# A change to a kernel

A Trainium2 kernel in raw Bass. Each change is traced through the code before it is run; then its result is given, and at the end why.

## The inputs

From the reference program:

~~~python
D_MODEL = 2048
BATCH = 1
SEQ = 256
DEPTH = 1
CHUNK = 64
RET_WIDTH = D_MODEL // 2
ATT_WIDTH = D_MODEL - RET_WIDTH
RET_HEADS = 8
ATT_HEADS = 8
RET_HEAD_DIM = RET_WIDTH // RET_HEADS
ATT_HEAD_DIM = ATT_WIDTH // ATT_HEADS
MIX_WIDTH = RET_WIDTH + ATT_WIDTH
IN_WIDTH = 4 * RET_WIDTH + 3 * ATT_WIDTH
LEFT_CHUNKS = 8
BAND = (LEFT_CHUNKS + 1) * CHUNK
REL_CLIP = 128
REL_SIZE = (CHUNK - 1) + REL_CLIP + 1
D_FF = 4 * D_MODEL
ROPE_BASE = 10000.0
EPS = 1e-6
GN_EPS = 1e-5
kernel_name = "hymba_retention_chunkattn_sqrelu_block"
_drawn_inputs = setup_inputs
def setup_inputs(seed: int = 0) -> dict:
    key = jax.random.key(seed)
    ks = jax.random.split(key, 12)
    f32 = jnp.float32
    nrm = lambda k, shape, scale: jax.random.normal(k, shape, f32) * scale
    return {
        "x": jax.random.normal(ks[0], (BATCH, SEQ, D_MODEL), f32),
        "norm1_g": 1.0 + nrm(ks[1], (DEPTH, D_MODEL), 0.05),
        "w_in": nrm(ks[2], (DEPTH, D_MODEL, IN_WIDTH), D_MODEL ** -0.5),
        "ret_norm_g": 1.0 + nrm(ks[3], (DEPTH, RET_WIDTH), 0.05),
        "q_norm_g": 1.0 + nrm(ks[4], (DEPTH, ATT_HEAD_DIM), 0.05),
        "k_norm_g": 1.0 + nrm(ks[5], (DEPTH, ATT_HEAD_DIM), 0.05),
        "rel_bias": nrm(ks[6], (DEPTH, ATT_HEADS, REL_SIZE), 0.2),
        "w_out": nrm(ks[7], (DEPTH, MIX_WIDTH, D_MODEL), MIX_WIDTH ** -0.5),
        "norm2_g": 1.0 + nrm(ks[8], (DEPTH, D_MODEL), 0.05),
        "w_ff1": nrm(ks[9], (DEPTH, D_MODEL, D_FF), D_MODEL ** -0.5),
        "w_ff2": nrm(ks[10], (DEPTH, D_FF, D_MODEL), D_FF ** -0.5),
    }
def setup_inputs(seed=0):
    import zlib
    import numpy as np
    out = dict(_drawn_inputs(seed))
    spreads = {}
    factors = {'ret_norm_g': 2.876, 'q_norm_g': 8.0, 'k_norm_g': 8.0, 'rel_bias': 3.01}
    for name, (base, spread) in spreads.items():
        noise = np.random.default_rng([zlib.crc32(name.encode()), seed]).standard_normal(out[name].shape)
        drawn = base * np.exp(spread * noise) if base else spread * noise
        out[name] = __import__('jax').numpy.asarray(drawn.astype(out[name].dtype))
    for name, factor in factors.items():
        out[name] = (out[name] * factor).astype(out[name].dtype)
    return out
~~~

## The kernel

This version passes the check below. Parts that the changes do not touch are left out, as marked.

~~~python
from contextlib import ExitStack
import numpy as np
import concourse.bass as bass
from concourse import mybir
P = 128
D_MODEL, SEQ, CHUNK = 2048, 256, 64
HEADS, HD = 8, 128
D_FF = 4 * D_MODEL
REL_CLIP = 128
EPS, GN_EPS = 1e-6, 1e-5
ROPE_BASE = 10000.0
MT = SEQ // P
KT = D_MODEL // P
N_ATT, N_RET, N = 3 * HD, 4 * HD, 512
SLAB_KT = 4
SLABS = KT // SLAB_KT
PIECES = 8
PIECE_KT = KT // PIECES
SLOTS = 4
AHEAD = 2
OUT_GROUPS = D_MODEL // N
# ... lines 22 to 29 stand in the diff
SCORE_COLS = SEQ + P
G_LAST = G_OUT + OUT_GROUPS - 2
RING = 3
RAW = 5
FORMS = 11
A11, A12, A22, S1, S2N, S3N, S4, REST = 0, 1, 2, 3, 4, 5, 6, 7
PAIRS = 4 * FF_ROUNDS
SLAB_ORDER = []
for _p in range(PAIRS + 1):
    SLAB_ORDER += [(_p - 1, "Z1")] + ([(_p - 1, "Q2")] if _p > 0 else []) + ([(_p, "Q1")] if _p < PAIRS else [])
    SLAB_ORDER += [(_p - 1, "Z2")] + ([(_p - 1, "P4")] if _p > 0 else []) + ([(_p, "P5")] if _p < PAIRS else [])
    SLAB_ORDER += [(_p - 1, "H1")] + ([(_p, "P6")] if _p < PAIRS else []) + [(_p - 1, "H2")]
    SLAB_ORDER += [(_p, "P7"), (_p, "P3")] if _p < PAIRS else []
SLAB_NO = {owner_step: s for s, owner_step in enumerate(SLAB_ORDER)}
# ... lines 44 to 46 left out
def hybrid_block(nc, x, x_cols, w_att, w_ret, w_out, w_up, w_down, gains, rel_windows, rope_cos, rope_sin, decay, out):
    f32, f32r = mybir.dt.float32, mybir.dt.float32r
    ALU, ACT, AX = mybir.AluOpType, mybir.ActivationFunctionType, mybir.AxisListType
    with ExitStack() as ctx:
# ... lines 51 to 63 left out
        w_hi = at("w_hi", 104, [P, RING * SLAB_KT * N], f32r)
        w_lo = at("w_lo", 128, [P, RING * SLAB_KT * N], f32r)
        raw = at("raw", 152, [P, RAW, SLAB_KT * N])
# ... lines 67 to 130 left out
        xc = [at(f"xc{b}", (200, 48, 52, 56)[b], [P, SLAB_KT * SEQ])[:] for b in range(SLABS)]
        acc = [[ctx.enter_context(nc.psum_tensor(f"acc{p}{m}", [P, N], f32)) for m in range(MT)] for p in range(2)]
        bankA, bankB, bankC, bankD = [ctx.enter_context(nc.psum_tensor(f"bank{b}", [P, N], f32)) for b in "ABCD"]
# ... lines 134 to 136 left out
        xc_in = [sem(f"xc_in{q}") for q in range(PIECES)]
# ... lines 138 to 141 left out
        xc_hi = sem("xc_hi")
        xc_lo = sem("xc_lo")
# ... lines 144 to 147 left out
        piece_used = sem("piece_used")
        m0_done = sem("m0_done")
        acc_read_act = sem("acc_read_act")
# ... lines 151 to 211 left out
        y_set = sem("y_set")
        z_set = sem("z_set")
        w_set = sem("w_set")
        s_blk_ok = sem("s_blk_ok")
# ... lines 216 to 247 left out
        def piece(buffer, q, first, last):
            start = q % SLOTS * PIECE_KT * N
            return buffer[:, start + first:start + last]
# ... lines 251 to 259 left out
        def sources(p):
            order = [(p - 1, "Z1")]
# ... lines 262 to 265 left out
            order.append((p - 1, "Z2"))
            if p < PAIRS:
                order += [(p, "b"), (p, "d")]
            return order + [(p - 1, "H1"), (p - 1, "H2")]
        LAST_READ = {"a": "P4", "b": "P7", "d": "P3", "e": "Q2"}
        READ_AT = {"Q1": "a", "P5": "a", "P6": "a", "P4": "a", "P7": "b", "P3": "d", "Q2": "e"}
        def ret_banks(u):
            return (bankA, bankB) if u % 2 else (bankC, bankD)
        def raw_plan():
            free = {4: (-5, 0), 0: (-4, 2), 1: (-3, 4), 2: (-2, 6), 3: (-1, 8)}
            uses = {r: 0 for r in range(RAW)}
            plan = {}
            for p in range(PAIRS + 1):
                for owner, name in sources(p):
                    r = min(free, key=lambda r: free[r][0])
                    uses[r] += 1
                    plan[owner, name] = (r, 16 * uses[r], free[r])
                    free[r] = (slab_no(owner, LAST_READ.get(name, name)), None)
            return plan
# ... lines 285 to 298 stand in the diff
                    plan[i, name] = (r, 16 * uses[r], free[r])
                    free[r] = in_slab(i, LAST_READ.get(name, name))
            return plan, free
        IN_PLAN, IN_FREE = in_plan()
# ... lines 303 to 309 stand in the diff
            if p < 0:
                return 1, ("Z1", "Z2", "H1", "H2").index(name)
            first, second = (3, 2) if kind(p) == "D" else (2, 3)
            return {"a": (0, 0), "b": (1, 0), "e": (0, 1), "d": (1, 1), "Z1": (1, first), "Z2": (1, second),
                    "H1": (0, first), "H2": (0, second)}[name]
        def raw_of(s):
            p, step = SLAB_ORDER[s]
            return PLAN[p, READ_AT.get(step, step)]
        def ring(s):
            return slice((s + 2) % RING * SLAB_KT * N, ((s + 2) % RING + 1) * SLAB_KT * N)
        def up_block(u, n):
            return 8 * (u // 4) + 4 * (u % 4) + n
        def added(p):
# ... lines 323 to 330 left out
        X_FORMS = {"Q1": 1, "P5": 3, "P6": 6, "P7": 6, "P3": 7, "Z1": 9, "Z2": 11}
        D_FORMS = {"Q1": 3, "P5": 4, "P6": 5, "P7": 6, "P3": 7, "Z1": 9, "Z2": 11}
        block = ctx.enter_context(nc.Block())
        @block.sync
        def _(sp):
            def load_slab(g, s, src, n):
# ... lines 337 to 340 left out
                sp.dma_start(raw[:, s, 0:SLAB_KT * n], src).then_inc(slab_in[s], 16)
            def load_group(g, table, index, n):
                for s in range(SLABS):
                    load_slab(g, s, table[bass.ds(index * (SLABS * P) + s * P, P), :], n)
            def load_in(i, name):
                r, _, after = IN_PLAN[i, name]
                if after >= 0:
                    sp.wait_ge(lo_done, 2 * after + 2)
                if name[0] in "IJ":
                    row, table, n = ((2 * i + (name[0] == "J")) * SLABS + int(name[1])) * P, w_att, N_ATT
                else:
                    c, k = {"a": (0, 0), "b": (1, 0), "e": (0, 1), "d": (1, 1), "Z1": (1, 2), "Z2": (1, 3),
                            "H1": (0, 2), "H2": (0, 3)}[name]
                    row, table, n = ((2 * i + c) * SLABS + k) * P, w_ret, N_RET
                sp.dma_start(raw[:, r, 0:SLAB_KT * n], table[row:row + P, :]).then_inc(in_raw[r], 16)
# ... lines 356 to 358 left out
                sp.dma_start(dec[:, u % 2, :], decay[:, RET_ORDER[u], :]).then_inc(decay_in[u % 2], 16)
            half_x, half_w = PIECE_KT * SEQ, PIECE_KT * N_ATT
            x_pieces = x_cols.rearrange("p k t -> p (k t)")
            for q in range(PIECES):
                s, o = q // 2, q % 2
                sp.dma_start(xc[s][:, o * half_x:(o + 1) * half_x],
                             x_pieces[:, q * half_x:(q + 1) * half_x]).then_inc(xc_in[q], 16)
                if s > 0:
                    sp.dma_start(raw[:, s, o * half_w:(o + 1) * half_w],
                                 w_att[s * P:(s + 1) * P, o * half_w:(o + 1) * half_w]).then_inc(
                                     slab_in[s] if o else half_in[s], 16)
            x_rows = x.rearrange("b (m p) d -> p (b m) d", p=P)
            for c in range(OUT_GROUPS):
# ... lines 372 to 387 stand in the diff
                    load_in(i, name)
                    if name == "J1":
                        load_decay(2 * i)
                    elif name == "Z1":
                        load_decay(2 * i + 1)
            load_group(G_OUT, w_out, 0, N)
            sp.wait_ge(piece_used, in_first(BLOCKS - 1, "P3") + 2)
            for c in range(OUT_GROUPS):
                sp.dma_start(xs[:, :, c * N:(c + 1) * N], x_rows[:, :, c * N:(c + 1) * N]).then_inc(x_in[c], 16)
            for c in range(1, OUT_GROUPS - 1):
                load_group(G_OUT + c, w_out, c, N)
            for p in range(PAIRS + 1):
                for owner, name in sources(p):
                    table, first = weights(owner)
# ... lines 402 to 407 left out
                    row = ((first + c) * SLABS + k) * P
# ... lines 409 to 415 left out
            for half in range(2):
                first = (OUT_GROUPS - 2) * N + half * (N // 2)
                sp.wait_ge(acc_read_dve, added(PAIRS - 1) + 4 + half)
                sp.dma_start(out_rows[:, 1, first:first + N // 2], xs[:, 1, first:first + N // 2]).then_inc(stored, 16)
            sp.wait_ge(stored, (4 * MT + 1) * 16)
        @block.gpsimd
        def _(pool):
# ... lines 423 to 429 left out
            nc.gpsimd.tensor_tensor(rstd1[:], me[:], neg_half[:, 0:MT], ALU.pow).then_inc(rstd1_ok, 1)
            pool.wait_ge(bias_in, 16)
            nc.gpsimd.memset(bias[0:CHUNK, :, P + CHUNK:2 * P], -1e30).then_inc(mask_ok, 1)
            def att_power(h):
                pool.wait_ge(a_ms_ok, h + 1)
                nc.gpsimd.tensor_tensor(a_rs[:], a_ms[:], neg_half[:], ALU.pow).then_inc(a_rs_ok, 1)
            def ret_power(u):
                pool.wait_ge(r_ve_ok, u + 1)
                nc.gpsimd.tensor_tensor(r_rs[:], r_ve[:], neg_half[:, 0:MT], ALU.pow).then_inc(r_rs_ok, 1)
            def add_ret(i, into, c, k, done, count):
                row = ((2 * i + c) * SLABS + k) * P
                nc.gpsimd.dma_start(raw[:, IN_PLAN[i, into][0], :], w_ret[row:row + P, :],
                                    accum_op=ALU.add).then_inc(done, 16)
# ... lines 443 to 451 stand in the diff
                ret_power(2 * i)
            ret_power(HEADS - 1)
            def add_slabs(p):
                table, first = weights(p)
                pool.wait_ge(summed, 2 * p + 1)
                row = ((first + 1) * SLABS + 1) * P
                nc.gpsimd.dma_start(raw[:, PLAN[p, "b"][0], :], table[row:row + P, :],
                                    accum_op=ALU.add).then_inc(b_summed, 16)
                pool.wait_ge(slab_lo, slab_no(p, "P6") + 1)
                row = (first * SLABS + 1) * P
                nc.gpsimd.dma_start(raw[:, PLAN[p, "a"][0], :], table[row:row + P, :],
                                    accum_op=ALU.add).then_inc(e_summed, 16)
            add_slabs(0)
# ... lines 465 to 469 left out
        def _(pe):
            def group(g, par, hi, lo, order, n, acc_free, work):
                for j in range(PIECES):
# ... lines 473 to 486 left out
                    for m in range(MT):
                        for t in range(PIECE_KT):
                            k = order[PIECE_KT * j + t]
                            last = j == PIECES - 1 and t == PIECE_KT - 1
                            mm = nc.tensor.matmul(acc[par][m][:, 0:n], hi[:, k, tile_cols(m)],
                                                  piece(w_lo, j, t * n, (t + 1) * n), start=False, stop=last)
                        if j == PIECES - 1 and m == 0:
                            mm.then_inc(m0_done, 1)
                    mm.then_inc(piece_used, 1)
# ... lines 496 to 526 left out
            def ret_T(u):
                pe.wait_ge(r_qk_ok, u + 1)
                first, second = ret_banks(u)
                for m in range(MT):
                    nc.tensor.transpose(first[:, tile_cols(m)], r_qk[:, m, 0:HD], ident[:])
# ... lines 532 to 548 left out
            def ret_ZT(u):
# ... lines 550 to 553 left out
            def stationary(step, m, t):
                if step in ("P5", "P6", "P7", "P3"):
                    f = ("P5", "P6", "P7", "P3").index(step)
                    return sf_hi[:, f, tile_cols(t)], sf_lo[:, f, tile_cols(t)]
                if step in ("Q1", "Q2", "P4"):
                    k, m = SLAB_KT * (step != "Q1") + t, int(step == "P4")
                else:
                    k = SLAB_KT * (int(step[1]) + (step[0] in "ZH")) + t
                return hT_hi[:, k, tile_cols(m)], hT_lo[:, k, tile_cols(m)]
            def in_banks(step):
                pairs = {"I": (bZ, bW), "J": (bH, bY), "Z": (bZ, bW), "H": (bH, bY)}
                if step[0] in pairs:
                    return list(zip(pairs[step[0]], range(MT)))
                return [({"Q1": bX, "P6": bX, "P7": bX, "P5": bF, "P3": bZ, "Q2": bH, "P4": bY}[step], None)]
            def in_free(i, step, m):
                if step == "I0" and i:
                    pe.wait_ge(acc_read_act, 8 * i - 3 + m)
                elif step == "J0" and i:
                    pe.wait_ge(acc_read_act, 8 * i - 1 + m)
                elif step == "Q1" and i:
                    pe.wait_ge(r_mix_lo, 2 * i - 1)
                elif step == "P5":
# ... lines 576 to 578 left out
                elif step == "P6":
                    pe.wait_ge(sf_lo_ok, 2)
                    pe.wait_ge(q1_kept, i + 1)
                elif step == "P7":
                    pe.wait_ge(sf_lo_ok, 3)
                    pe.wait_ge(z_set, i + 1)
                elif step == "P3":
                    pe.wait_ge(sf_lo_ok, 4)
                elif step == "Z1" and m == 1:
                    pe.wait_ge(w_set, i + 1)
                elif step == "Q2":
                    pe.wait_ge(h_set, i + 1)
                elif step == "P4":
                    pe.wait_ge(y_set, i + 1)
            def in_piece(q):
                i, step, half = in_step(q)
                n, banks = in_cols(step), in_banks(step)
                tiles = [2 * half, 2 * half + 1]
                pe.wait_ge(hi_done, q + 1)
                if i == 0 and step[0] == "I":
                    pe.wait_ge(xc_hi, q + 1)
                for bank, m in banks:
                    if half == 0:
                        in_free(i, step, m)
                    for t in tiles:
                        fresh = step in ("I0", "J0", "Q1", "P5") and t == 0
                        wide = N if fresh else n
                        start = (t - 2 * half) * n
                        nc.tensor.matmul(bank[:, 0:wide], stationary(step, m, t)[0], piece(w_hi, q, start, start + wide),
                                         start=fresh, stop=False, skip_group_check=True)
                if i == 0 and step[0] == "I":
                    pe.wait_ge(xc_lo, q + 1)
                for bank, m in banks:
                    for t in tiles:
                        start = (t - 2 * half) * n
# ... lines 614 to 616 left out
                for bank, m in banks:
                    for t in tiles:
                        start = (t - 2 * half) * n
                        mm = nc.tensor.matmul(bank[:, 0:n], stationary(step, m, t)[0], piece(w_lo, q, start, start + n),
                                              start=False, stop=t == SLAB_KT - 1, skip_group_check=True)
                    if half and m == 0 and step in ("I3", "J3", "Z2", "H2"):
                        mm.then_inc(m0_done, 1)
                mm.then_inc(piece_used, 1)
            in_order = list(range(KT))
            pe.wait_ge(ident_ok, 1)
            for _ in range(WARM_UP):
                nc.tensor.matmul(bankD[:, 0:P], ident[:], ident[:], start=True, stop=True)
            work = {}
# ... lines 630 to 636 stand in the diff
                at_piece(i, 36, ret_scores, 2 * i)
                at_piece(i, 37, ret_y, 2 * i)
                at_piece(i + 1, 1, ret_ZT, 2 * i)
                late = i == BLOCKS - 1
# ... lines 641 to 647 stand in the diff
                    f()
            work = {j: work.get(8 * G_OUT + j, []) for j in range(PIECES)}
            work[2] = work[2] + [lambda: pe.wait_ge(a_mix_lo, HEADS)]
            work[3] = work[3] + [lambda: pe.wait_ge(r_mix_lo, HEADS - 2)]
            work[6] = work[6] + [lambda: pe.wait_ge(r_mix_lo, HEADS)]
            def x_blocks(c):
                pe.wait_ge(acc_read_dve, 2 * (c + 1))
                for m in range(MT):
                    n = 2 * c + m
                    if n >= 2:
                        pe.wait_ge(x_stage, n - 1)
                    for t in range(SLAB_KT):
                        mm = nc.tensor.transpose(bT[m][:, tile_cols(t)], xs[:, m, c * N + t * P:c * N + (t + 1) * P],
# ... lines 661 to 666 left out
            def product(p, step, form, bank, first=False):
# ... lines 668 to 675 left out
                for t in range(SLAB_KT):
                    cols = slice(t * N, (t + 1) * N)
                    nc.tensor.matmul(bank[:], hi[:, form, tile_cols(t)], wh[:, cols], start=first and t == 0, stop=False,
# ... lines 679 to 682 left out
                for t in range(SLAB_KT):
                    cols = slice(t * N, (t + 1) * N)
                    mm = nc.tensor.matmul(bank[:], hi[:, form, tile_cols(t)], wl[:, cols], start=False,
                                          stop=t == SLAB_KT - 1, skip_group_check=True)
                mm.then_inc(slab_used, 1)
            def last_slab(p, step):
                form = REST + (0 if place(p, step)[1] == 2 else MT)
                s, half = slab_no(p, step), N // 2
                pe.wait_ge(slab_lo, s + 1)
                wh, wl = w_hi[:, ring(s)], w_lo[:, ring(s)]
                for m, bank, first, end in ((0, bH, 0, N), (1, bY, 0, half), (1, bX, half, N)):
                    for t in range(SLAB_KT):
                        cols = slice(t * N + first, t * N + end)
                        fresh = bank is bX and t == 0
                        nc.tensor.matmul(bank[:, first:end], dF_hi[:, form + m, tile_cols(t)], wh[:, cols], start=fresh,
                                         stop=False, skip_group_check=True)
                        nc.tensor.matmul(bank[:, first:end], dF_hi[:, form + m, tile_cols(t)], wl[:, cols], start=False,
                                         stop=False, skip_group_check=True)
                        mm = nc.tensor.matmul(bank[:, first:end], dF_lo[:, form + m, tile_cols(t)], wh[:, cols],
                                              start=False, stop=t == SLAB_KT - 1, skip_group_check=True)
                    mm.then_inc((slab_used if bank is bX else half_used), 1)
            def rest(p, step, banks, closes=False, between=None):
# ... lines 705 to 713 left out
                for m in range(MT):
                    if step == "Z1" and m == 1:
                        pe.wait_ge(w_seed, p + 1)
                    for t in range(SLAB_KT):
# ... lines 718 to 722 left out
                        mm = nc.tensor.matmul(banks[m][:], lo[:, form + m, tile_cols(t)], wh[:, cols], start=False,
                                              stop=t == SLAB_KT - 1, skip_group_check=True)
# ... lines 725 to 729 left out
            def rest_out(step, j):
# ... lines 731 to 733 left out
                for m in range(MT):
# ... lines 735 to 737 left out
                    for t in range(SLAB_KT):
                        k = MIX_ORDER[SLAB_KT * j + t]
# ... lines 740 to 744 left out
                        mm = nc.tensor.matmul(bank[:], zT_lo[:, k, tile_cols(m)], wh[:, cols], start=False,
                                              stop=t == SLAB_KT - 1, skip_group_check=True)
# ... lines 747 to 749 left out
            def hid_blocks(u, second):
                g = u // 4
                for m in range(MT):
# ... lines 753 to 762 left out
                    for t in range(SLAB_KT):
                        mm = nc.tensor.transpose(bT[m][:, tile_cols(t)], hid[:, m, t * P:(t + 1) * P], ident[:])
                    mm.then_inc(hid_tr, 1)
            for p in range(PAIRS + 1):
                prev, live = p - 1, p < PAIRS
                was_up = kind(prev) == "U"
                if prev < 0:
                    rest_out("Z1", 0)
                else:
                    rest(prev, "Z1", (bZ, bW), between=(lambda: hid_blocks(p - 2, 1)) if kind(p - 2) == "U" else None)
                    pe.wait_ge(h_seed, p)
                    product(prev, "Q2", A12, bH)
                if live:
                    product(p, "Q1", A11, bX, first=True)
                if prev < 0:
                    x_blocks(OUT_GROUPS - 2)
                    rest_out("Z2", 1)
                else:
                    rest(prev, "Z2", (bZ, bW), closes=True)
                    pe.wait_ge(y_seed, p)
                    product(prev, "P4", A22, bY)
                if live:
                    if p > 0:
                        pe.wait_ge(p5_ok, p)
                    product(p, "P5", S1, bF, first=True)
                if prev < 0:
                    rest_out("H1", 2)
                else:
                    rest(prev, "H1", (bH, bY))
                if live:
                    pe.wait_ge(q1_ok, p + 1)
                    product(p, "P6", S2N, bX)
                if was_up:
                    hid_blocks(prev, 0)
                if prev < 0:
                    rest_out("H2", 3)
                elif live:
                    rest(prev, "H2", (bH, bY), closes=True)
                else:
                    last_slab(prev, "H2")
                if live:
                    pe.wait_ge(z_seed, p + 1)
                    product(p, "P7", S3N, bX)
                    product(p, "P3", S4, bZ)
# ... lines 807 to 809 left out
        def _(act):
            def hi_piece(g, q, n):
                if q % 2 == 0:
                    act.wait_ge(slab_in[q // 2], 16 * (g - G_OUT) + 32)
                act.wait_ge(piece_used, 8 * g + q + 1 - SLOTS)
# ... lines 815 to 817 left out
            def in_hi(q):
                i, step, half = in_step(q)
                r, loaded, _ = IN_PLAN[i, READ_AT.get(step, step)]
                if i == 0 and step[0] == "I":
                    act.wait_ge(slab_in[q // 2] if half else half_in[q // 2], 16)
                elif half == 0 and step == "P5":
                    act.wait_ge(in_summed, 2 * i + 1)
                elif half == 0 and step == "P6":
                    act.wait_ge(in_summed, 2 * i + 2)
                elif half == 0 and step == "P7":
                    act.wait_ge(in_b, 16 * i + 16)
                elif half == 0 and step == "P4":
                    act.wait_ge(in_e, 16 * i + 16)
                elif half == 0:
                    act.wait_ge(in_raw[r], loaded)
                if q >= SLOTS:
                    act.wait_ge(piece_used, q + 1 - SLOTS)
                n = PIECE_KT * in_cols(step)
                nc.scalar.activation(piece(w_hi, q, 0, n), raw[:, r, half * n:(half + 1) * n], ACT.Copy).then_inc(hi_done, 1)
            def group(g, n, n_next, work):
                for j in range(PIECES):
                    if j + AHEAD < PIECES:
                        hi_piece(g, j + AHEAD, n)
                    elif n_next:
                        hi_piece(g + 1, j + AHEAD - PIECES, n_next)
                    for f in work.get(j, ()):
                        f()
            def evacuate(closing, last, banks, dst, n):
                act.wait_ge(rstd1_ok, 1)
                for m in range(MT):
                    if m == 0:
                        act.wait_ge(m0_done, closing)
                    else:
                        act.wait_ge(piece_used, last + 1)
                    nc.scalar.activation(dst[:, m, :], banks[m][:, 0:n], ACT.Copy,
                                         scale=rstd1[:, m:m + 1]).then_inc(acc_read_act, 1)
            def att_proj(h):
                i, step = h // 2, "IJ"[h % 2] + "3"
                evacuate(4 * i + 1 + h % 2, in_first(i, step) + 1, (bH, bY) if h % 2 else (bZ, bW), ap_, N_ATT)
            def att_squares(h):
# ... lines 858 to 864 left out
            def att_qT(h):
                act.wait_ge(a_T, h + 1)
                nc.scalar.activation(a_qT[:], bankA[:, 0:SEQ], ACT.Copy, scale=gq[:, 0:1]).then_inc(a_qT_ok, 1)
            def att_exp(h):
# ... lines 869 to 872 left out
            def att_pT(h):
                act.wait_ge(a_PT, h + 1)
                nc.scalar.activation(a_pT[:], bankB[:, 0:SCORE_COLS], ACT.Copy).then_inc(a_pT_ok, 1)
            def att_mix(h):
                act.wait_ge(a_pv, h + 1)
                nc.scalar.activation(zT_hi[:, HEADS + h, :], bankA[:, 0:SEQ], ACT.Copy).then_inc(a_mix_hi, 1)
            def ret_proj(u):
                i, step = u // 2, "HZ"[u % 2 == 0] + "2"
                evacuate(4 * i + 3 + u % 2, in_first(i, step) + 1, (bH, bY) if u % 2 else (bZ, bW), rp, N_RET)
# ... lines 882 to 887 left out
            def ret_scale(u):
# ... lines 889 to 893 left out
            def ret_mix(u):
                h = RET_ORDER[u]
                act.wait_ge(r_ZT, u + 1)
                nc.scalar.activation(zT_hi[:, h, :], ret_banks(u)[0][:, 0:SEQ], ACT.Copy,
                                     scale=gv[:, GV_RET + h:GV_RET + h + 1]).then_inc(r_mix_hi, 1)
            def keep_in_q1(i):
                act.wait_ge(piece_used, in_first(i, "Q1") + 2)
                if i:
                    act.wait_ge(h_set, i)
                nc.scalar.activation(in_q1[:], bX[:], ACT.Copy).then_inc(q1_kept, 1)
            def keep_in_p5(i):
                act.wait_ge(piece_used, in_first(i, "P5") + 2)
                if i:
                    act.wait_ge(w_set, i)
                nc.scalar.activation(in_p5[:], bF[:], ACT.Copy).then_inc(p5_kept, 1)
            def set_y(i):
                act.wait_ge(piece_used, in_first(i, "P7") + 2)
                act.wait_ge(acc_read_act, 8 * i + 4)
                nc.scalar.activation(bY[:], bX[:], ACT.Copy).then_inc(y_set, 1)
            def set_h(i):
                act.wait_ge(q1_kept, i + 1)
                act.wait_ge(acc_read_act, 8 * i + 3)
                nc.scalar.activation(bH[:], in_q1[:], ACT.Copy).then_inc(h_set, 1)
            def s_hi(f):
                act.wait_ge(ms_ok, 1)
                act.wait_ge(s_mix_ok, f + 1)
                nc.scalar.activation(sf_hi[:, f, :], s_mix[:, f, :], ACT.Copy).then_inc(sf_hi_ok, 1)
            def x_hi(e):
                act.wait_ge(xc_in[e], 16)
                for k in range(2 * e, 2 * e + 2):
                    ins = nc.scalar.activation(hT_hi[:, k, :], xc[e // 2][:, (k % SLAB_KT) * SEQ:(k % SLAB_KT + 1) * SEQ],
                                               ACT.Copy, scale=gv[:, GV_NORM1 + k:GV_NORM1 + k + 1])
                ins.then_inc(xc_hi, 1)
# ... lines 927 to 937 left out
                if before:
                    act.wait_ge(squared, before)
                nc.scalar.activation(spare, xs[:, m, c * N:(c + 1) * N], ACT.Square, scale=D_MODEL ** -0.5,
                                     accum_out=sums[:, m, c:c + 1]).then_inc(squared, 1)
            def x_squares():
                for c in range(OUT_GROUPS):
                    act.wait_ge(x_in[c], 16)
                    squares(0, c, ss, c)
            work = {}
            def at_piece(i, pos, f, *args):
                work.setdefault(IN_PIECES * i + pos, []).append(lambda: f(*args))
            at_piece(0, PIECES - 1, x_squares)
            for f, pos in enumerate((9, 10, 13, 14)):
# ... lines 951 to 973 stand in the diff
                at_piece(i + 1, 0, ret_proj, u + 1)
# ... lines 975 to 982 stand in the diff
                    x_hi(nxt)
                if nxt < 8 * G_OUT:
                    in_hi(nxt)
                else:
                    hi_piece(G_OUT, nxt - 8 * G_OUT, N)
                if q == PIECES:
                    act.wait_ge(gq_ok, 1)
                for f in work.get(q, ()):
                    f()
            group(G_OUT, N, N, {j: work.get(8 * G_OUT + j, []) for j in range(PIECES)})
            def hi_slab(s):
                if s >= len(SLAB_ORDER):
                    return
                p, step = SLAB_ORDER[s]
                r, loaded, _ = raw_of(s)
                if step == "P5":
                    act.wait_ge(summed, 2 * p + 1)
                elif step == "P6":
                    act.wait_ge(summed, 2 * p + 2)
                elif step == "P7":
                    act.wait_ge(b_summed, 16 * p + 16)
                elif step == "P4":
# ... lines 1005 to 1007 left out
                if s == 1:
                    act.wait_ge(piece_used, 8 * G_LAST + 6)
                elif s == 2:
                    act.wait_ge(piece_used, 8 * G_LAST + 8)
# ... lines 1012 to 1045 left out
            def relu(u, n):
                if n % 2 == 0:
                    act.wait_ge(half_used, 2 * u + 2 + n // 2)
                else:
                    act.wait_ge(slab_used, slab_no(u, "H2" if n >= 2 else "Z2") + 1)
# ... lines 1051 to 1057 left out
            def keep_q1(p):
                act.wait_ge(slab_used, slab_no(p, "Q1") + 1)
# ... lines 1060 to 1062 left out
            def keep_p5(p):
                act.wait_ge(slab_used, slab_no(p, "P5") + 1)
# ... lines 1065 to 1071 left out
            def seed_y(p):
                act.wait_ge(slab_used, slab_no(p, "P7") + 1)
# ... lines 1074 to 1085 left out
            for p in range(PAIRS + 1):
                prev, s = p - 1, slab_no(p - 1, "Z1")
# ... lines 1088 to 1166 left out
        def _(dve):
            def in_lo(q):
                i, step, half = in_step(q)
                n = PIECE_KT * in_cols(step)
                dve.wait_ge(hi_done, q + 1)
                nc.vector.tensor_tensor(piece(w_lo, q, 0, n), raw[:, IN_PLAN[i, READ_AT.get(step, step)][0],
                                                                  half * n:(half + 1) * n],
                                        piece(w_hi, q, 0, n).bitcast(f32), ALU.subtract).then_inc(lo_done, 1)
            def in_sum(i, other, read):
                r, o = IN_PLAN[i, "a"][0], IN_PLAN[i, other]
                dve.wait_ge(in_raw[o[0]], o[1])
                dve.wait_ge(lo_done, in_first(i, read) + 2)
                nc.vector.tensor_tensor(raw[:, r, :], raw[:, r, :], raw[:, o[0], :], ALU.add).then_inc(in_summed, 1)
            def set_z(i):
                dve.wait_ge(p5_kept, i + 1)
                dve.wait_ge(piece_used, in_first(i, "P6") + 2)
# ... lines 1183 to 1189 stand in the diff
                c, m = b // 2, b % 2
                tiles = slice(SLAB_KT * c, SLAB_KT * (c + 1))
# ... lines 1192 to 1203 stand in the diff
                nc.vector.tensor_tensor(s_mix[:, f, :], a, b, op).then_inc(s_mix_ok, 1)
            def s_lo(f):
                dve.wait_ge(sf_hi_ok, f + 1)
# ... lines 1207 to 1212 stand in the diff
                s_mix_of(2, s_blk[:, 0, :], s_blk[:, 1, :], ALU.subtract, 0)
                s_mix_of(3, s_blk[:, 2, :], s_mix[:, 1, :], ALU.add, 2)
            def lo_piece(g, q, n):
                dve.wait_ge(hi_done, 8 * g + q + 1)
                nc.vector.tensor_tensor(piece(w_lo, q, 0, PIECE_KT * n),
                                        raw[:, q // 2, (q % 2) * PIECE_KT * n:(q % 2 + 1) * PIECE_KT * n],
                                        piece(w_hi, q, 0, PIECE_KT * n).bitcast(f32),
                                        ALU.subtract).then_inc(lo_done, 1)
            def group(g, n, n_next, work):
                for j in range(PIECES):
                    if j + AHEAD < PIECES:
                        lo_piece(g, j + AHEAD, n)
                    elif n_next:
                        lo_piece(g + 1, j + AHEAD - PIECES, n_next)
                    for f in work.get(j, ()):
                        f()
            def att_mean_squares(h):
                dve.wait_ge(a_ss_ok, h + 1)
                nc.vector.tensor_scalar(a_ms[:], a_ss[:], EPS, None, ALU.add).then_inc(a_ms_ok, 1)
            def att_norm(h):
# ... lines 1233 to 1239 left out
            def att_kT(h):
# ... lines 1241 to 1243 left out
            def att_bias_max(h):
# ... lines 1245 to 1254 left out
            def att_probs(h):
# ... lines 1256 to 1261 left out
            def att_mix(h):
# ... lines 1263 to 1265 left out
            def ret_rotate(u):
                dve.wait_ge(rope_in, 2 * 16)
                dve.wait_ge(acc_read_act, 8 * (u // 2) + 6 + 2 * (u % 2))
                for m in range(MT):
# ... lines 1270 to 1273 left out
                    for half in range(2):
                        src = qk.rearrange("p (s f d) -> p s f d", s=2, f=2)[:, :, 1 - half, :]
                        dst = r_s[:, m, :].rearrange("p (s f d) -> p s f d", s=2, f=2)[:, :, half, :]
                        sin = sinb[:, m, half * HD // 2:(half + 1) * HD // 2].rearrange("p (a d) -> p a d", a=1)
                        ins = nc.vector.tensor_tensor(dst, src, sin.to_broadcast([P, 2, HD // 2]), ALU.mult)
                ins.then_inc(r_cs_ok, 1)
            def ret_rotated(u):
# ... lines 1281 to 1315 left out
            def ret_mix(u):
# ... lines 1317 to 1322 left out
            def x_lo(e):
                dve.wait_ge(xc_hi, e + 1)
                for k in range(2 * e, 2 * e + 2):
                    ins = nc.vector.scalar_tensor_tensor(
                        out=hT_lo[:, k, :], in0=xc[e // 2][:, (k % SLAB_KT) * SEQ:(k % SLAB_KT + 1) * SEQ],
                        scalar=gv[:, GV_NORM1 + k:GV_NORM1 + k + 1], in1=hT_hi[:, k, :].bitcast(f32),
                        op0=ALU.mult, op1=ALU.subtract)
                ins.then_inc(xc_lo, 1)
# ... lines 1331 to 1335 left out
            def x_mean_squares():
                for c in range(OUT_GROUPS):
                    dve.wait_ge(x_in[c], 16)
                    cols = xs[:, 1, c * N:(c + 1) * N]
                    nc.vector.tensor_tensor_reduce(rp[:, c % MT, :], cols, cols, 1.0 / D_MODEL, 0.0,
                                                   ALU.mult, ALU.add, ss[:, 1, c:c + 1]).then_inc(squared_dve, 1)
                    if c:
                        dve.wait_ge(squared_dve, c)
                dve.wait_ge(squared_dve, OUT_GROUPS)
                dve.wait_ge(squared, OUT_GROUPS)
                nc.vector.tensor_reduce(ms[:], ss[:], AX.X, ALU.add).then_inc(ms_ok, 1)
                dve.wait_ge(ms_ok, 1)
                nc.vector.tensor_scalar(me[:], ms[:], EPS, None, ALU.add).then_inc(me_ok, 1)
# ... lines 1349 to 1394 stand in the diff
                    x_lo(nxt)
                if nxt < 8 * G_OUT:
                    in_lo(nxt)
                else:
                    lo_piece(G_OUT, nxt - 8 * G_OUT, N)
                for f in work.get(q, ()):
                    f()
            group(G_OUT, N, N, {j: work.get(8 * G_OUT + j, []) for j in range(PIECES)})
            def add_to_stream(g, par, c):
                dve.wait_ge(x_in[c], 32)
                for m in range(MT):
                    if m == 0:
                        dve.wait_ge(m0_done, 4 * BLOCKS + g - G_OUT + 1)
                    else:
                        dve.wait_ge(piece_used, 8 * g + 8)
# ... lines 1410 to 1423 left out
            def x_stage_block(n, slot):
                c, m = n // 2, n % 2
                dve.wait_ge(x_tr, n + 1)
                gain = gv[:, GV_NORM2 + SLAB_KT * c:GV_NORM2 + SLAB_KT * (c + 1)].rearrange("p (k t) -> p k t", t=1)
                nc.vector.tensor_tensor(sx[:, slot, :].rearrange("p (k t) -> p k t", k=SLAB_KT),
                                        bT[m][:].rearrange("p (k t) -> p k t", k=SLAB_KT),
                                        gain.to_broadcast([P, SLAB_KT, P]), ALU.mult).then_inc(x_stage, 1)
# ... lines 1431 to 1474 left out
            def add_bank(p, n):
                if n % 2 == 0:
                    dve.wait_ge(half_used, 2 * p + 2 + n // 2 if p >= 0 else 1)
                else:
                    dve.wait_ge(slab_used, slab_no(p, "H2" if n >= 2 else "Z2") + 1)
# ... lines 1480 to 1484 left out
            def seed_z(p):
                dve.wait_ge(p5_ok, p + 1)
                dve.wait_ge(slab_used, slab_no(p, "P6") + 1)
# ... lines 1488 to 1499 left out
            for p in range(PAIRS + 1):
                prev, s = p - 1, slab_no(p - 1, "Z1")
# ... lines 1502 to 1525 left out
                if not live:
# ... lines 1527 to 1533 left out
                    c, half = OUT_GROUPS - 2, N // 2
# ... lines 1535 to 1538 left out
                    dve.wait_ge(slab_used, slab_no(prev, "H2") + 1)
                    right = xs[:, 1, c * N + half:(c + 1) * N]
                    nc.vector.tensor_tensor(right, bX[:, half:N], right, ALU.add).then_inc(acc_read_dve, 1)
# ... lines 1542 to 1592 left out
def tables():
    f32 = np.float32
    half = HD // 2
    inv_freq = (ROPE_BASE ** (-np.arange(half, dtype=f32) / half)).astype(f32)
# ... lines 1597 to 1603 left out
def slabs(w, order=range(KT)):
    t = w.reshape(KT, P, -1)[list(order)].reshape(SLABS, SLAB_KT, P, -1)
    return t.transpose(0, 2, 1, 3).reshape(SLABS * P, -1)
def kernel(x, norm1_g, w_in, ret_norm_g, q_norm_g, k_norm_g, rel_bias, w_out, norm2_g, w_ff1, w_ff2):
# ... lines 1608 to 1611 left out
    head = lambda first, last, h: w[:, first:last, h, :].reshape(D_MODEL, -1)
# ... lines 1613 to 1640 left out
~~~

## The check

Each version is built for the chip and then run in the instruction-level simulator with its race detector on. The run must end, and the outputs must be finite and agree with the reference within bounds. A version can fail by a data race, a semaphore race, a deadlock, NaN or inf, wrong values, a read of memory that it has not written, or a refusal by the build. The simulator fills memory that was never written with NaN and refuses most reads of bytes that still belong to an earlier tile. The race detector takes semaphore waits and drains, with what follows from them, as order. Queue order serves between TensorE's matmuls and transposes, except in the row-tile case below; on another engine it does not order a compute instruction's write after an earlier compute instruction's read, whatever the distance. It also counts as data races, when nothing orders them, two engines on one PSUM bank and 32-partition quadrant, reads included; two matmuls from different row tiles of one tiling mode into one bank and quadrant; and two Pool instructions in which different Q7 cores both read or both write the same 16 partitions, the cores being counted from each operand's start partition. A wait on an engine's compute instruction covers its earlier compute instructions. Most reads of SBUF or PSUM bytes last written under another tensor's name are refused, padding included.

## Change 1, to the kernel above

~~~diff
--- before.py
+++ after.py
@@ -22,8 +22,10 @@
 WARM_UP = 13
 FF_ROUNDS = D_FF // D_MODEL
 BLOCKS = HEADS // 2
-STEPS = "I0 I1 I2 I3 J0 Q1 J1 P5 J2 P6 J3 P7 P3 Z1 Q2 Z2 P4 H1 H2".split()
-LOADS = "I0 I1 I2 I3 J0 a J1 b J2 d J3 Z1 e Z2 H1 H2".split()
+FIRST_STEPS = "I0 I1 I2 I3 J0 Q1 J1 P5 J2 P6 J3 P7 P3 Z1 Q2 Z2 P4 H1 H2".split()
+FIRST_LOADS = "I0 I1 I2 I3 J0 a J1 b J2 d J3 Z1 e Z2 H1 H2".split()
+STEPS = "I0 I1 I2 Q1 I3 J0 P5 J1 P6 J2 P7 J3 P3 Z1 Q2 Z2 P4 H1 H2".split()
+LOADS = "I0 I1 I2 a b I3 J0 d J1 J2 J3 Z1 e Z2 H1 H2".split()
 IN_PIECES = 2 * len(STEPS)
 G_OUT = BLOCKS * IN_PIECES // PIECES
 RET_ORDER = [h + 1 - 2 * (h % 2) for h in range(HEADS)]
@@ -285,14 +287,16 @@
         def slab_no(p, step):
             return SLAB_NO[p, step]
         PLAN = raw_plan()
+        def steps(i):
+            return STEPS if i else FIRST_STEPS
         def in_slab(i, step):
-            return len(STEPS) * i + STEPS.index(step)
+            return len(STEPS) * i + steps(i).index(step)
         def in_first(i, step):
             return 2 * in_slab(i, step)
         def in_plan():
             free, uses, plan = {r: -1 for r in range(RAW)}, {r: 0 for r in range(RAW)}, {}
             for i in range(BLOCKS):
-                for name in LOADS:
+                for name in LOADS if i else FIRST_LOADS:
                     r = min(free, key=lambda r: free[r])
                     if i > 0 or name[0] != "I":
                         uses[r] += 1
@@ -303,7 +307,7 @@
         def in_step(q):
             s, half = divmod(q, 2)
             i, n = divmod(s, len(STEPS))
-            return i, STEPS[n], half
+            return i, steps(i)[n], half
         def in_cols(step):
             return N_ATT if step[0] in "IJ" else N
         def place(p, name):
@@ -372,16 +376,16 @@
                 sp.dma_start(xs[:, :, c * N:(c + 1) * N], x_rows[:, :, c * N:(c + 1) * N]).then_inc(x_in[c], 16)
                 if c == 0:
                     load_in(0, "J0")
-            for name in LOADS[5:8]:
+            for name in FIRST_LOADS[5:8]:
                 load_in(0, name)
             sp.dma_start(bias[:], rel_windows).then_inc(bias_in, 16)
-            load_in(0, LOADS[8])
+            load_in(0, FIRST_LOADS[8])
             sp.dma_start(cosb[:], rope_cos.rearrange("(m p) d -> p m d", p=P)).then_inc(rope_in, 16)
             sp.dma_start(sinb[:], rope_sin.rearrange("(m p) d -> p m d", p=P)).then_inc(rope_in, 16)
             sp.wait_ge(xc_lo, KT // 2)
             load_decay(0)
             load_decay(1)
-            for name in LOADS[9:]:
+            for name in FIRST_LOADS[9:]:
                 load_in(0, name)
             for i in range(1, BLOCKS):
                 for name in LOADS:
@@ -443,9 +447,9 @@
             for i in range(BLOCKS):
                 if i:
                     ret_power(2 * i - 1)
-                att_power(2 * i)
                 pool.wait_ge(in_summed, 2 * i + 1)
                 add_ret(i, "b", 1, 1, in_b, i)
+                att_power(2 * i)
                 pool.wait_ge(lo_done, in_first(i, "P6") + 2)
                 add_ret(i, "a", 0, 1, in_e, i)
                 att_power(2 * i + 1)
@@ -630,7 +634,9 @@
             def at_piece(i, pos, f, *args):
                 work.setdefault(IN_PIECES * i + pos, []).append(lambda: f(*args))
             for i in range(BLOCKS):
-                for h, places in ((2 * i, (13, 15, 19, 21)), (2 * i + 1, (27, 28, 31, 33))):
+                first = (13, 15, 20, 22), (27, 28, 31, 33)
+                rest = (14, 16, 20, 22), (28, 30, 33, 34)
+                for h, places in zip((2 * i, 2 * i + 1), rest if i else first):
                     for pos, f in zip(places, (att_T, att_scores, att_PT, att_pv)):
                         at_piece(i, pos, f, h)
                 at_piece(i, 35, ret_T, 2 * i)
@@ -641,7 +647,7 @@
                 at_piece(i + 1, 1 if late else 3, ret_T, 2 * i + 1)
                 at_piece(i + 1, 2 if late else 4, ret_scores, 2 * i + 1)
                 at_piece(i + 1, 3 if late else 5, ret_y, 2 * i + 1)
-                at_piece(i + 1, 5 if late else 7, ret_ZT, 2 * i + 1)
+                at_piece(i + 1, 5 if late else 8, ret_ZT, 2 * i + 1)
             for q in range(8 * G_OUT):
                 in_piece(q)
                 for f in work.get(q, ()):
@@ -951,23 +957,32 @@
                 at_piece(0, pos, s_hi, f)
             for i in range(BLOCKS):
                 h, u, late = 2 * i, 2 * i, i == BLOCKS - 1
-                at_piece(i, 8, att_proj, h)
-                at_piece(i, 9, att_squares, h)
-                at_piece(i, 12, keep_in_q1, i)
-                at_piece(i, 13, att_qT, h)
-                at_piece(i, 16, keep_in_p5, i)
+                b = int(i > 0)
+                if b:
+                    at_piece(i, 8, keep_in_q1, i)
+                at_piece(i, (8, 10)[b], att_proj, h)
+                at_piece(i, (9, 11)[b], att_squares, h)
+                if not b:
+                    at_piece(i, 12, keep_in_q1, i)
+                at_piece(i, (16, 14)[b], keep_in_p5, i)
+                at_piece(i, (13, 14)[b], att_qT, h)
                 at_piece(i, 17, att_exp, h)
-                at_piece(i, 19, att_pT, h)
-                at_piece(i, 21, att_mix, h)
-                at_piece(i, 22, att_proj, h + 1)
-                at_piece(i, 23, set_y, i)
-                at_piece(i, 24, att_squares, h + 1)
-                at_piece(i, 25, set_h, i)
-                at_piece(i, 27, att_qT, h + 1)
-                at_piece(i, 29, att_exp, h + 1)
-                at_piece(i, 31, att_pT, h + 1)
-                at_piece(i, 32, ret_proj, u)
-                at_piece(i, 33, att_mix, h + 1)
+                at_piece(i, 20, att_pT, h)
+                at_piece(i, 22, att_mix, h)
+                at_piece(i, (22, 24)[b], att_proj, h + 1)
+                at_piece(i, (23, 24)[b], set_y, i)
+                at_piece(i, (24, 25)[b], att_squares, h + 1)
+                at_piece(i, (25, 26)[b], set_h, i)
+                at_piece(i, (27, 28)[b], att_qT, h + 1)
+                at_piece(i, (29, 31)[b], att_exp, h + 1)
+                if b:
+                    at_piece(i, 32, ret_proj, u)
+                    at_piece(i, 33, att_pT, h + 1)
+                    at_piece(i, 34, att_mix, h + 1)
+                else:
+                    at_piece(i, 31, att_pT, h + 1)
+                    at_piece(i, 32, ret_proj, u)
+                    at_piece(i, 33, att_mix, h + 1)
                 at_piece(i, 34, ret_exp, u)
                 at_piece(i, 35, ret_qT, u)
                 at_piece(i + 1, 0, ret_scale, u)
@@ -975,8 +990,8 @@
                 at_piece(i + 1, 1, ret_mix, u)
                 at_piece(i + 1, 0 if late else 2, ret_exp, u + 1)
                 at_piece(i + 1, 1 if late else 3, ret_qT, u + 1)
-                at_piece(i + 1, 4 if late else 6, ret_scale, u + 1)
-                at_piece(i + 1, 5 if late else 7, ret_mix, u + 1)
+                at_piece(i + 1, 4 if late else 7, ret_scale, u + 1)
+                at_piece(i + 1, 5 if late else 8, ret_mix, u + 1)
             for q in range(8 * G_OUT):
                 nxt = q + AHEAD
                 if nxt < PIECES:
@@ -1183,7 +1198,7 @@
                 dve.wait_ge(acc_read_act, 8 * i + 1)
                 nc.vector.tensor_tensor(bZ[:], in_p5[:], bX[:], ALU.subtract).then_inc(z_set, 1)
             def set_w(i):
-                dve.wait_ge(y_set, i + 1)
+                dve.wait_ge(piece_used, in_first(i, "P7") + 2)
                 dve.wait_ge(acc_read_act, 8 * i + 2)
                 nc.vector.tensor_tensor(bW[:], in_p5[:], bX[:], ALU.subtract).then_inc(w_set, 1)
             def s_block(b):
@@ -1192,12 +1207,10 @@
                 nc.vector.tensor_tensor(s_blk[:, b, :].rearrange("p (k t) -> p k t", k=SLAB_KT),
                                         hT_hi[:, tiles, tile_cols(m)].bitcast(f32),
                                         hT_lo[:, tiles, tile_cols(m)].bitcast(f32), ALU.add).then_inc(s_blk_ok, 1)
-            def s_first():
-                dve.wait_ge(xc_hi, PIECES)
-                dve.wait_ge(xc_lo, PIECES)
-                for b in (1, 3, 0, 2):
-                    s_block(b)
-                dve.wait_ge(s_blk_ok, 4)
+            def s_first(b):
+                dve.wait_ge(xc_hi, SLAB_KT)
+                dve.wait_ge(xc_lo, SLAB_KT)
+                s_block(b)
             def s_mix_of(f, a, b, op, after):
                 if after:
                     dve.wait_ge(s_mix_ok, after)
@@ -1207,6 +1220,7 @@
                 nc.vector.tensor_tensor(sf_lo[:, f, :], s_mix[:, f, :], sf_hi[:, f, :].bitcast(f32),
                                         ALU.subtract).then_inc(sf_lo_ok, 1)
             def s_second():
+                dve.wait_ge(s_blk_ok, 4)
                 s_mix_of(0, s_blk[:, 1, :], s_blk[:, 3, :], ALU.subtract, 0)
                 s_mix_of(1, s_mix[:, 0, :], s_blk[:, 0, :], ALU.subtract, 1)
             def s_third():
@@ -1349,46 +1363,46 @@
             work = {}
             def at_piece(i, pos, f, *args):
                 work.setdefault(IN_PIECES * i + pos, []).append(lambda: f(*args))
+            for pos, b in ((3, 1), (4, 3), (5, 0), (6, 2)):
+                at_piece(0, pos, s_first, b)
+            at_piece(0, PIECES - 1, s_second)
             at_piece(0, PIECES - 1, x_mean_squares)
-            at_piece(0, PIECES - 1, s_first)
-            at_piece(0, 8, s_second)
-            at_piece(0, 10, s_lo, 0)
-            at_piece(0, 12, s_third)
-            at_piece(0, 13, s_lo, 1)
-            at_piece(0, 16, s_lo, 2)
-            at_piece(0, 17, s_lo, 3)
+            at_piece(0, 8, s_third)
+            for f, pos in enumerate((9, 12, 15, 18)):
+                at_piece(0, pos, s_lo, f)
             for i in range(BLOCKS):
                 h, u, late = 2 * i, 2 * i, i == BLOCKS - 1
-                at_piece(i, 10, att_mean_squares, h)
-                at_piece(i, 11, att_norm, h)
-                at_piece(i, 11, in_sum, i, "b", "Q1")
-                at_piece(i, 13, att_kT, h)
-                at_piece(i, 14, in_sum, i, "d", "P5")
-                at_piece(i, 15, att_bias_max, h)
+                b = int(i > 0)
+                at_piece(i, (10, 8)[b], in_sum, i, "b", "Q1")
+                at_piece(i, (14, 12)[b], in_sum, i, "d", "P5")
+                at_piece(i, (10, 12)[b], att_mean_squares, h)
+                at_piece(i, (11, 13)[b], att_norm, h)
+                at_piece(i, (13, 14)[b], att_kT, h)
+                at_piece(i, (15, 16)[b], att_bias_max, h)
                 at_piece(i, 18, att_probs, h)
-                at_piece(i, 20, set_z, i)
-                at_piece(i, 21, att_mix, h)
-                at_piece(i, 23, set_w, i)
-                at_piece(i, 24, att_mean_squares, h + 1)
-                at_piece(i, 26, att_norm, h + 1)
-                at_piece(i, 27, att_kT, h + 1)
-                at_piece(i, 28, att_bias_max, h + 1)
-                at_piece(i, 30, att_probs, h + 1)
+                at_piece(i, (20, 19)[b], set_z, i)
+                at_piece(i, 22, att_mix, h)
+                at_piece(i, (23, 22)[b], set_w, i)
+                at_piece(i, (24, 26)[b], att_mean_squares, h + 1)
+                at_piece(i, (26, 27)[b], att_norm, h + 1)
+                at_piece(i, (27, 28)[b], att_kT, h + 1)
+                at_piece(i, (28, 30)[b], att_bias_max, h + 1)
+                at_piece(i, (30, 32)[b], att_probs, h + 1)
                 at_piece(i, 33, ret_rotate, u)
-                at_piece(i, 33, att_mix, h + 1)
+                at_piece(i, (33, 34)[b], att_mix, h + 1)
                 at_piece(i, 34, ret_rotated, u)
                 at_piece(i, 35, ret_kT, u)
                 at_piece(i, 35, ret_sigmoid, u)
                 at_piece(i, 36, ret_decay, u)
                 at_piece(i, 37, ret_norm, u)
-                at_piece(i + 1, 0 if late else 1, ret_rotate, u + 1)
-                at_piece(i + 1, 0 if late else 2, ret_rotated, u + 1)
+                at_piece(i + 1, 0, ret_rotate, u + 1)
+                at_piece(i + 1, 0 if late else 1, ret_rotated, u + 1)
                 at_piece(i + 1, 1, ret_mix, u)
                 at_piece(i + 1, 1 if late else 3, ret_kT, u + 1)
                 at_piece(i + 1, 1 if late else 3, ret_sigmoid, u + 1)
                 at_piece(i + 1, 2 if late else 4, ret_decay, u + 1)
                 at_piece(i + 1, 3 if late else 5, ret_norm, u + 1)
-                at_piece(i + 1, 5 if late else 7, ret_mix, u + 1)
+                at_piece(i + 1, 5 if late else 8, ret_mix, u + 1)
             for q in range(8 * G_OUT):
                 nxt = q + AHEAD
                 if nxt < PIECES:
~~~

### Trace

1. Diff, in order.
- Constants: `FIRST_STEPS`/`FIRST_LOADS` keep the old order. The new `STEPS` puts Q1 third, P5 6, P6 8, P7 10 and J3 11. `LOADS` moves a, b and d earlier.
- `steps(i)`, `in_slab`, `in_plan`, `in_step` and the sync loads use one list for block 0 and the other for later blocks. They touch `raw` slots, `in_raw` and `lo_done`.
- Pool: `add_ret(i, "b", ...)` goes before `att_power(2 * i)`.
- TensorE: positions of att work and `ret_ZT`.
- ScalarE: positions of `keep_in_q1`, `keep_in_p5`, `att_*`, `set_y`, `set_h` and `ret_*`.
- VectorE: `set_w` waits on `piece_used` instead of `y_set`. `s_first` is split into four and waits for 4 instead of 8. `s_second` takes the `s_blk_ok` wait. `s_*`, `in_sum`, `att_*`, `set_*` and `ret_*` move.

2. Step numbering. Both lists hold 19 names, so `IN_PIECES` = 38 and G_OUT = 4*38/8 = 19 stay. In block 0, Q1 is at pieces 10-11, P5 14-15, P6 18-19, P7 22-23 and P3 24-25. Later blocks have Q1 6-7, I3 8-9, P5 12-13, P6 16-17, P7 20-21, J3 22-23 and P3 24-25. The order I3, J3, Z2, H2 is kept, so the `m0_done` values 4i+1..4i+4 still name the same events. Numbering closes.

3. Do raw slots collide? Block 0 ends with frees r0 16, r1 15, r2 14, r3 17, r4 18. Block 1 (base 19):
- I0 r2, I1 r1, I2 r0
- a r3 (after 17, until 35), b r4 (after 18, until 29)
- I3 r2 (after 19), J0 r1 (after 20), d r0 (after 21, until 31)
- J1 r2 (after 23), J2 r1 (after 24), J3 r2 (after 26), Z1 r1 (after 28)
- e r4 (after 29), Z2 r2, H1 r0, H2 r1

Each load waits `lo_done` for its slot's last slab, which precedes the new owner's step. Block 3 has the same shape, ending at r0 74, r1 72, r2 71, r3 73, r4 75. The load of e over b waits for P7's lo; that follows P7's hi, which waits `in_b`. The sum that reads d in r0 precedes P3's lo on VectorE. No collision.

4. Can the sums deadlock? In block 1 `in_sum(b)` at 8 waits `lo_done` for relative piece 7; VectorE has issued up to 10. P5's hi (piece 12, issued at ScalarE 10) needs it. `in_sum(d)` at 12 needs lo 13, with 14 issued, and P6's hi is issued at 14. In block 0 the sum at 10 needs lo 11, with 12 issued. Pool now waits `in_summed` before `att_power`; the sum at VectorE 10 stands before `att_mean_squares` at 10 and `att_norm` at 11, so Pool is released. P7's hi at ScalarE 18 needs `in_b`, which Pool issues before `att_power`. No cycle.

5. The s chain. `s_block(b)` reads tiles 4c..4c+3 with c = b//2 in {0, 1}, so k is 0..7. Each `xc_hi` step covers two k, so 4 is enough for data. At position 3 `x_lo` is issued up to 5. `s_second` waits `s_blk_ok` 4. `s_third` reads `s_mix[:, 1]` after `s_mix_ok` 2. `s_lo` at 9, 12, 15, 18 follows `s_hi` at 9, 10, 13, 14, and precedes the TensorE waits at 14, 18, 22, 24. Whether `s_blk` or `s_mix` shares bytes with `xc` or `xs` is settled in left-out lines; it stays undecided.

6. Att positions in later blocks. `att_proj` at 10 waits `piece_used` for I3 (8-9). `att_squares` is at 11, mean squares at 12, norm at 13, `att_T` at 14, scores at 16, bias max at 16, exp at 17, probs at 18, PT at 20 and pv at 22. `set_z` at 19 waits P6's pieces 16-17 and `p5_kept` (ScalarE 14), before P7 at 20. The order of dependence is forward only.

7. The lost `y_set` wait. `set_y`, printed whole:
`act.wait_ge(piece_used, in_first(i, "P7") + 2)`, `act.wait_ge(acc_read_act, 8 * i + 4)`, `nc.scalar.activation(bY[:], bX[:], ACT.Copy).then_inc(y_set, 1)`. It reads bank bX on ScalarE.
`set_w` now: `dve.wait_ge(piece_used, in_first(i, "P7") + 2)`, `dve.wait_ge(acc_read_act, 8 * i + 2)`, then `tensor_tensor(bW[:], in_p5[:], bX[:], ALU.subtract)`. It reads bank bX on VectorE. The destinations bY and bW differ, but the source bank is the same on all 128 partitions. Is anything else keeping the two reads apart?

8. Block 0: both want `piece_used` 24. `set_w` is at VectorE position 23, `set_y` at ScalarE position 23. Before `set_w`, VectorE runs `in_lo(25)`, which waits `hi_done` 26; ScalarE issues that hi before its works at 23, so it does not cover `set_y`. The `acc_read_act` 2 wait names `att_proj(0)`, earlier still. In the other direction, `set_y` waits `acc_read_act` 4, from `att_proj(1)` at ScalarE 22, and `piece_used` 24, whose pieces need lo 23 from VectorE position 21. Neither covers `set_w`. No path exists in either direction, and both become ready at the same event.

9. Block 1 and after: `set_w` is at VectorE 22 behind `in_lo(24)`; `set_y` is at ScalarE 24 behind `att_proj(h + 1)`, which waits pieces 22-23. Piece 23 needs lo 23, issued at VectorE 21, before `set_w`. The hi 26 issued at ScalarE 24 waits `piece_used` for pieces up to 22. lo 25, the first lo issued after `set_w`, is needed by piece 25 and by the load of H1, and `set_y` waits for neither. Block 3 repeats this at base 114. Unordered again.

10. Does read against read matter? The Trainium skill's PSUM page says two different engines on one bank and quadrant at once raise `PSUM_COLLISION`, ScalarE-read with VectorE-read included, with wrong data for colliding readers. The check counts it as a data race too. The removed wait was the only order between these two reads.

11. Weighing. Slots, sums, numbering and semaphore values hold. The s-buffer placement is undecided, and would also be a race or a wrong value if bad. The bX reads by `set_y` and `set_w` have no order in any block and are first met in block 0, where both are released by `piece_used` 24. The forecast is a PSUM bank conflict reported as a data race.

Verdict before the run: it fails with a data race (chance of passing: 5 in 100).

### Result

The version failed with a data race.

~~~text
PsumBankConflict: PSUM bank conflict (core 0): DVE READ(bankC) and the earlier Activation READ(bankC) both use PSUM bank 6, partitions 0-31, and nothing orders them: the earlier instruction is Activation instruction #70 and engine DVE is only synchronized with Activation instructions through #69.
Prior Instruction I-7051 : ACT Activation wait:S[acc_read_act]>=4 out=[dt.float32@acc11_set:[[512, 128], [1, 512]]] in=[dt.float32@bankC_set:[[512, 128], [1, 512]], 0, 1, 0] func=ActivationFunctionType.Copy  update:S[y_set]++1
Current Instruction I-8918 : DVE TensorTensor wait:S[acc_read_act]>=2 out=[dt.float32@acc01_set:[[512, 128], [1, 512]]] in=[dt.float32@in_p5_71_set:[[512, 128], [1, 512]], dt.float32@bankC_set:[[512, 128], [1, 512]]] op=AluOpType.subtract  update:S[w_set]++1
~~~

## Trying a fix

Step 8 found it: Activation instruction #70 is block 0's `set_y` (wait 4), and the DVE TensorTensor (wait 2) is `set_w`; both read bankC, known as bX. One order is required; making `set_y` wait for `w_set` keeps the change's earlier release of `set_w`.

~~~diff
--- before.py
+++ after.py
@@ -914,4 +914,5 @@
                 nc.scalar.activation(in_p5[:], bF[:], ACT.Copy).then_inc(p5_kept, 1)
             def set_y(i):
+                act.wait_ge(w_set, i + 1)
                 act.wait_ge(piece_used, in_first(i, "P7") + 2)
                 act.wait_ge(acc_read_act, 8 * i + 4)
~~~

The wait for `w_set` i + 1 puts each ScalarE read of bX after the VectorE read, in all four blocks. `set_w` needs P7 and `acc_read_act` 8i + 2, both issued before `set_y`; in block 0 hi 25 is also issued first, so no cycle appears. The next `w_set` increment follows later ScalarE work. The moved later-block work, unreached at the failure, remains the main risk. Chance of passing: 77 in 100.

The patched version passed the check.

The run confirms that the fault is gone and that no other stops the simulated run; the patched version was not run on a chip. The patch cures it: it orders the two reads in the reverse of the old direction and keeps `set_w` free of `set_y`. Given up is any overlap of the two, which one bank forbids anyway. `set_y` keeps its `piece_used` wait, which `w_set` already implies. In the fix's reasoning, "each ScalarE read of bX" should say `set_y`'s read: `keep_in_q1` also reads bX on ScalarE, and it comes before `set_w`, since P6 waits for `q1_kept`. The argument against a cycle also does not follow VectorE's `att_mix`, which stands before `set_w` and whose body is in left-out lines; only the passing run settles that.

## Why change 1 failed

The deciding rule stands in the check's text: two engines on one PSUM bank and 32-partition quadrant need an order, reads included. Before the change, `dve.wait_ge(y_set, i + 1)` in `set_w` supplied it. The Trainium skill's PSUM page agrees that two colliding reads raise an error and can return wrong data; a chip would be harmed when the reads overlap (not run).

The trace in hindsight. The forecast was right. Steps 7 to 10 decided it, naming the pair, the bank and the lost wait.

- Step 1, "puts Q1 third": Q1 has index 3, the fourth entry.
- Step 3, "r0 16, r1 15, r2 14, r3 17, r4 18": the plan gives r1 14, r2 15, r3 18, r4 17. Block 1 then has r1 and r2, and r3 and r4, exchanged throughout: I0 in r1, a in r4, b and e in r3. "r0 74, r1 72, r2 71, r3 73, r4 75" should read r0 74, r1 71, r2 72, r3 75, r4 73. The frees waited on in block 1 stand.
- Step 4, "P7's hi at ScalarE 18": this holds for the later blocks only; in block 0 it is issued at 20.
- Step 8, "both become ready at the same event": `set_y` also needs `acc_read_act` 4, `set_w` only 2.

Step 5 left the s-buffer placement to unseen lines; the patched version keeps those lines and passes, which settles it for the simulator only.

To carry over. When a change swaps a wait on another engine's instruction for a wait on the common producer, check whether both instructions touch one PSUM bank and quadrant, two reads included, and whether any other path still orders them.
